# A change to a kernel

A Trainium2 kernel in raw Bass. Each change is traced through the code before it is run; then its result is given, and at the end why.

## The inputs

From the reference program:

~~~python
D_MODEL = 1024
BATCH = 1
SEQ = 256
DEPTH = 2
DEC_BATCH = 8
DEC_SEQ = 4
PAST_LEN = 256
PAGE_SIZE = 128
N_HEADS = 8
HEAD_DIM = D_MODEL // N_HEADS
IDX_HEADS = 8
IDX_DIM = 64
IDX_TOPK = 256
IDX_QBLOCK = 64
ATTN_SCALE = HEAD_DIM ** -0.5
ATTN_SPLITS = (N_HEADS * HEAD_DIM,
               2 * N_HEADS * HEAD_DIM,
               3 * N_HEADS * HEAD_DIM,
               3 * N_HEADS * HEAD_DIM + IDX_HEADS * IDX_DIM,
               3 * N_HEADS * HEAD_DIM + IDX_HEADS * IDX_DIM + IDX_DIM)
ATTN_IN = 3 * N_HEADS * HEAD_DIM + IDX_HEADS * IDX_DIM + IDX_DIM + IDX_HEADS
GM_CHUNK = 128
GM_WIDTH = D_MODEL
GM_GROUPS = 8
GM_GROUP_DIM = GM_WIDTH // GM_GROUPS
D_FF = 2816
N_EXPERTS = 8
TOP_K_EXPERTS = 2
D_FF_EXPERT = 3584
N_ATTN_LAYERS = (DEPTH + 1) // 2
N_GMLP_LAYERS = DEPTH // 2
EPS = 1e-6
NEG = -1e30
kernel_name = 'dsa_gmlp_hybrid_step'
~~~

The reference program's inputs, by name, type and shape:

~~~text
x_prompt: float32 [1, 256, 1024]
x_sample: float32 [8, 4, 1024]
cache_k: float32 [1, 20, 128, 8, 128]
cache_v: float32 [1, 20, 128, 8, 128]
cache_kidx: float32 [1, 20, 128, 64]
page_table: int32 [8, 2]
norm_mix: float32 [2, 1024]
norm_ffn: float32 [2, 1024]
attn_w_in: float32 [1, 1024, 3656]
attn_g_q: float32 [1, 128]
attn_g_k: float32 [1, 128]
attn_g_kidx: float32 [1, 64]
attn_w_out: float32 [1, 1024, 1024]
gm_w_in: float32 [1, 1024, 2048]
gm_ln_g: float32 [1, 1024]
gm_ln_b: float32 [1, 1024]
gm_w_s: float32 [1, 8, 128, 128]
gm_b_s: float32 [1, 8, 128]
gm_w_out: float32 [1, 1024, 1024]
ffn_w_gate: float32 [1, 1024, 2816]
ffn_w_up: float32 [1, 1024, 2816]
ffn_w_down: float32 [1, 2816, 1024]
moe_w_router: float32 [1, 1024, 8]
moe_w_gate: float32 [1, 8, 1024, 3584]
moe_w_up: float32 [1, 8, 1024, 3584]
moe_w_down: float32 [1, 8, 3584, 1024]
~~~

## The kernel

This version passes the check below. Parts that the changes do not touch are left out, as marked.

~~~python
import itertools
from contextlib import ExitStack
import concourse.bass as bass
from concourse import mybir
from concourse.alu_op_type import AluOpType as ALU
F32 = mybir.dt.float32
F32R = mybir.dt.float32r
I32 = mybir.dt.int32
ACT = mybir.ActivationFunctionType
AX = mybir.AxisListType
P = 128
D = 1024
# ... lines 13 to 18 left out
H, HD = 8, 128
# ... lines 20 to 26 left out
E = 8
# ... lines 28 to 30 left out
RING = 7
# ... lines 32 to 35 left out
SCALE = HD ** -0.5
MAXBLK = (T + P - 1) // P
ITEMS = E * MAXBLK
FAR = 1000.0
V_AT = 11
HP = P // 2
QU = 4
WRING = 4
NQ = NSEQ // 4
WD = 3
OW = 3
GATE, UP, DOWN = range(3)
HALF = SLOT // 2
BODY = []
for _c in range(1, NCH + 1):
    BODY += [(GATE, _c), (UP, _c), (DOWN, _c - 1)]
LAST = BODY[:-3] + BODY[-1:]
PRO = [(GATE, 0), (UP, 0)]
PER_ITEM = len(BODY)
HI = 2 * PER_ITEM
HPRO = 2 * len(PRO)
NH = 3
U0 = 2 * RING
class Bank:
    def __init__(self, banks, full, freed):
        self.banks, self.full_sem, self.freed_sem = banks, full, freed
        self.order, self.index = [], {}
    def add(self, name, consumer):
        self.index[name] = len(self.order)
        self.order.append(consumer)
    def ap(self, name):
        return self.banks[self.index[name] % len(self.banks)]
    def full(self, name):
        return self.full_sem, self.index[name] + 1
    def freed(self, name):
        n = self.index[name]
        who = self.order[n]
        return self.freed_sem[who], self.order[:n + 1].count(who)
    def free_sem(self, name):
        return self.freed_sem[self.order[self.index[name]]]
    def room(self, engine, name):
        n = self.index[name] - len(self.banks)
        if n >= 0:
            who = self.order[n]
            engine.wait_ge(self.freed_sem[who], self.order[:n + 1].count(who))
def build(nc, a, out):
    ctx = ExitStack()
    def sem(name):
        return ctx.enter_context(nc.semaphore(name))
    def sb(name, shape, dt=F32, stack=None):
        return (stack or ctx).enter_context(nc.sbuf_tensor(name, shape, dt))
    def both(name, shape, stack=None):
        with ExitStack() as under:
            bits12 = sb(name + "_r", shape, F32R, stack=under)
        return sb(name, shape, stack=stack), bits12
    rings = [both(f"ring{i}", [P, SLOT]) for i in range(RING - 1)]
    idx = ExitStack()
    qiz = sb("qiz", [P, IH, T], stack=idx)
    qix = sb("qix", [P, NSEQ, IH, TS], stack=idx)
    kisq = sb("kisq", [P, T], stack=idx)
    rls = sb("rls", [P, 2, WS], stack=idx)
    selm4 = sb("selm4", [P, 2, NS, IH], stack=idx)
    idx.close()
    assert IH * T + NSEQ * NS + T + 2 * WS + 2 * NS * IH <= SLOT
    rings += [both(f"ring{RING - 1}", [P, SLOT])]
    ring, ring_r = zip(*rings)
    ident = sb("ident", [P, P])
    ones = sb("ones", [P, P])
    under = ExitStack()
    hs = sb("hs", [P, KD, NS], stack=under)
    under.close()
    upper = sb("upper", [P, P])
    iota = sb("iota", [P, P])
    epst = sb("epst", [P, 1])
    sum4 = sb("sum4", [P, NS])
    trunk = ExitStack()
    xT = sb("xT", [P, KD, T], stack=trunk)
    hT, hT_r = both("hT", [P, KD, T], trunk)
    bmask = sb("bmask", [NS, NSEQ], stack=trunk)
    rep4 = sb("rep4", [TS, NS], stack=trunk)
    gT = sb("gT", [P, 35], stack=trunk)
    rt = sb("rt", [P, T], stack=trunk)
    rk = sb("rk", [P, 4], stack=trunk)
    early = ExitStack()
    hE, hE_r = both("hE", [P, KD, T], early)
    SEL0 = NS // 2
    under = ExitStack()
    pair_pad = sb("pair_pad", [P, SEL0 + H * NS], stack=under)
    under.close()
    vmask3 = sb("vmask3", [NS, TS, NSEQ], stack=early)
    vmask = sb("vmask", [NS, TS], stack=early)
    rep8 = sb("rep8", [IH, P], stack=early)
    small = sb("small", [35, P], stack=early)
    assert TS * NSEQ + TS + 4 + 2 * P >= SEL0 + H * NS
    selm = sb("selm", [P, 2, NS], stack=early)
    rep32 = sb("rep32", [NS, P], stack=early)
    wi = sb("wi", [P, 2, IH], stack=early)
    wiT = sb("wiT", [IH, NS], stack=early)
    selw = sb("selw", [P, 2, NS], stack=early)
    kiT = sb("kiT", [P, T], stack=early)
    kitok = sb("kitok", [P, 3, ID], stack=early)
    sc0 = sb("sc0", [P, P], stack=early)
    sc1 = sb("sc1", [P, NP], stack=early)
    scs = sb("scs", [NS, WS], stack=early)
    m8 = sb("m8", [P, 8], stack=early)
    madd_s = sb("madd_s", [NS, PAST + NS], stack=early)
    madd_t = sb("madd_t", [NS, TS], stack=early)
    maddr = sb("maddr", [P, PAST + NS], stack=early)
    big, big_r = both("big", [P, 6 * CH], early)
    rl = big[:].rearrange("p (g c) -> p g c", g=6)
    ktok = big[:].rearrange("p (m c) -> p m c", m=3)
    kieps = big[:, KD * T:KD * T + T]
    xin = ktok
    hN = big[:, 0:KD * T].rearrange("p (k t) -> p k t", k=KD)
    so_rows = big[:, 0:2 * P]
    own = big[0:NS, CH + H * NS:CH + 2 * H * NS]
    stat = big[:, 2 * CH:3 * CH].rearrange("p (a b c) -> p a b c", a=PAGES, b=NSEQ)
    under = ExitStack()
    so_sb = sb("so_sb", [P, 2, D], stack=under)
    under.close()
    qT = sb("qT", [P, H, T], stack=early)
    kT = sb("kT", [P, H, T], stack=early)
    sq2 = sb("sq2", [P, 2, T], stack=early)
    rt2 = sb("rt2", [P, 2, T], stack=early)
    qkv = ExitStack()
    wde = sb("wde", [P, WRING, 1024], F32R, stack=qkv)
    qkv.close()
    KT = sb("KT", [P, 2, H, P], stack=early)
    sm = sb("sm", [P, 2, CH], stack=early)
    st = sb("st", [P, 4, 8], stack=early)
    PT = sb("PT", [P, 2, CH], stack=early)
    pt_i = sb("pt_i", [1, NSEQ * PAGES], I32, stack=early)
    under = ExitStack()
    tok = sb("tok", [P, 3, D], stack=under)
    qz = sb("qz", [P, H * NSEQ, NS], stack=under)
# ... lines 171 to 176 stand in the diff
    hL, hL_r = both("hL", [P, KD, T], dense)
    ffn = ExitStack()
    hh = sb("hh", [P, NFB, T], F32R, stack=ffn)
    hhl, hhl_r = both("hhl", [P, NFB, T], ffn)
    sg = sb("sg", [P, 2, T], stack=ffn)
    hU = sb("hU", [P, KD, T], F32R, stack=ffn)
    usq = sg
    oh, ol = hh[:, 0:H, :], hhl_r[:, 0:H, :]
    woh = hh[:, H:NFB, :].rearrange("p f t -> p (f t)")[:, 0:OW * 1024].rearrange("p (n c) -> p n c", n=OW)
    ffn.close()
    gm = ExitStack()
    gv = sb("gv", [P, 3, D], stack=gm)
    gu = sb("gu", [P, KD, T], stack=gm)
    lng = sb("lng", [NS, D], stack=gm)
    gvo = sb("gvo", [NS, D], stack=gm)
    lnrow = sb("lnrow", [8, P], stack=gm)
    lnT = sb("lnT", [P, 8], stack=gm)
    lnb = sb("lnb", [P, D], stack=gm)
    wsr = sb("wsr", [P, 8, P], stack=gm)
    wsT = sb("wsT", [P, 8, P], stack=gm)
    wsS = sb("wsS", [NS, 8, NS], stack=gm)
    wst4 = sb("wst4", [NS, 8, TS], stack=gm)
    bsb = sb("bsb", [P, 8, P], stack=gm)
    bn = sb("bn", [P, 3, 12], stack=gm)
    mv = sb("mv", [P, 3, 4], stack=gm)
    gm.close()
    dense.close()
    trunk.close()
    moe = ExitStack()
    wqh = sb("wqh", [P, NH, HALF], F32R, stack=moe)
    assert NH * HALF >= 2 * KD * T + 1024
    htok = sb("htok", [P, 5, D], F32R, stack=moe)
    sel = sb("sel", [P, 3, E], stack=moe)
    slot_of = sb("slot_of", [P, 3, ITEMS + 1], stack=moe)
    comb = sb("comb", [P, 3, ITEMS + 1], stack=moe)
    cnt_i = sb("cnt_i", [1, 1], I32, stack=moe)
    pick = sb("pick", [P, 3, P], F32R, stack=moe)
    pickT = sb("pickT", [P, 3 * P], F32R, stack=moe)
    under = ExitStack()
    squares = sb("squares", [P, 3, CH], stack=under)
    under.close()
    xgh = sb("xgh", [P, KD, P], F32R, stack=moe)
    xgl = sb("xgl", [P, KD, P], F32R, stack=moe)
    under = ExitStack()
    first_hi = sb("first_hi", [P, HALF], F32R, stack=under)
    under.close()
    assert HALF == 2 * D
    ysb, ysbh = both("ysbh", [P, D], moe)
    xgr, ysbl = both("ysbl", [P, D], moe)
    heTh = sb("heTh", [P, CH], F32R, stack=moe)
    route = ExitStack()
    lg = sb("lg", [P, 3, 2 * E], stack=route)
    wk = sb("wk", [P, 3, 2 * E], stack=route)
    r8 = sb("r8", [P, 3, 8], stack=route)
    l8 = sb("l8", [P, 3, 8], stack=route)
    ex = sb("ex", [P, 3, E], stack=route)
    cden = sb("cden", [P, 3, 4], stack=route)
    pos = sb("pos", [P, 3, E], stack=route)
    cnt = sb("cnt", [P, 8], stack=route)
    route.close()
    heTl = sb("heTl", [P, CH], F32R, stack=moe)
    he = sb("he", [P, CH], stack=moe)
    xtok = sb("xtok", [P, 3, D], stack=moe)
    router_only = ExitStack()
    sb("first_lo", [P, HALF], F32R, stack=router_only)
    uT = sb("uT", [P, KD, T], stack=router_only)
    wr = sb("wr", [P, KD, E], stack=router_only)
    wrg = sb("wrg", [P, KD, NS], stack=router_only)
    lgT = sb("lgT", [P, T], stack=router_only)
    router_only.close()
    wql = sb("wql", [P, NH, HALF], F32R, stack=moe)
    empty = sb("empty", [ITEMS, P, 2], I32, stack=moe)
    entry = sb("entry", [P, 3, 2, 2], I32, stack=moe)
    flat = sb("flat", [P, 3, E], stack=moe)
    ahead = sb("ahead", [P, 3, E], stack=moe)
    mine = sb("mine", [P, 3, 2, 2, E], stack=moe)
    first = sb("first", [P, 3, E], stack=moe)
    row_at = sb("row_at", [P, 3, 2], I32, stack=moe)
    slots_from = sb("slots_from", [P, 2], I32, stack=moe)
    slots_to = sb("slots_to", [P, 2], I32, stack=moe)
# ... lines 257 to 263 left out
    a_full, a_act, a_dve = sem("a_full"), sem("a_act"), sem("a_dve")
# ... lines 265 to 275 left out
    const, zeros, chain, achain, pchain = (sem(n) for n in ("const", "zeros", "chain", "achain", "pchain"))
    sq_act, sq_dve, root, h_ready = (sem(n) for n in ("sq_act", "sq_dve", "root", "h_ready"))
    par_ok, kisq_ok, kiroot, kiT_ok, kip2_ok, kieps_ok = (sem(n) for n in ("par_ok", "kisq_ok", "kiroot", "kiT_ok", "kip2_ok", "kieps_ok"))
# ... lines 279 to 434 left out
        last = min(4 * i + 3, NFB - 1)
# ... lines 436 to 445 left out
    early = {RING - 1: 0, RING: 1, RING + 1: RING - 1}
    def stream_slot(n):
        return early.get(n, n % RING)
# ... lines 449 to 638 left out
    def _(pool):
        done = [0]
        def link(ins):
            done[0] += 1
            ins.then_inc(pchain, 1)
            pool.wait_ge(pchain, done[0])
# ... lines 645 to 689 left out
        nc.gpsimd.tensor_copy(qz[:, :, 0:TS].rearrange("p (h b) t -> p h b t", h=H),
                              qT[:, :, NP:T].rearrange("p h (b t) -> p h b t", t=TS)).then_inc(qz_ok, 1)
# ... lines 692 to 712 left out
        last = nc.gpsimd.memset(htok[2 * NS:P, 4, :].bitcast(F32), 0.0)
# ... lines 714 to 758 left out
        def two(dst, a_, b_, op):
            link(nc.gpsimd.tensor_tensor(dst, a_, b_, op))
# ... lines 761 to 773 left out
        two(mine[:, :, 0, 0, :], ahead[:], chosen, ALU.mult)
        two(mine[:, :, 1, 0, :], chosen, mine[:, :, 0, 0, :], ALU.subtract)
        pool.wait_ge(comb_ok, 1)
        for choice in range(2):
            two(mine[:, :, choice, 1, :], mine[:, :, choice, 0, :], weight, ALU.mult)
            two(mine[:, :, choice, 0, :], mine[:, :, choice, 0, :], first[:], ALU.mult)
        parts = mine[:].rearrange("p m c k e -> p (m c k) e")
        for n in (4, 2, 1):
            two(parts[:, :, 0:n], parts[:, :, 0:n], parts[:, :, n:2 * n], ALU.add)
        nc.gpsimd.tensor_copy(row_at[:], mine[:, :, :, 0, 0])
        link(nc.gpsimd.tensor_copy(entry[:, :, :, 1].bitcast(F32), mine[:, :, :, 1, 0]))
# ... lines 785 to 801 left out
        def look_up(dst, item, landed):
            pool.sem_inc(looks, 1)
            pool.dma_start(dst[:], slots_of_item[bass.ds(item, 1), :, :].rearrange("o p c -> (o p) c"))\
# ... lines 805 to 829 left out
    def _(act):
        nonlocal N_STORED
        done = [0]
        def link(ins):
            done[0] += 1
            ins.then_inc(achain, 1)
            act.wait_ge(achain, done[0])
        def copy(dst, src):
            return nc.scalar.activation(dst, src, ACT.Copy)
        def store(dst, src):
            nonlocal N_STORED
            N_STORED += 1
            act.dma_start(dst, src).then_inc(stored, 16)
# ... lines 843 to 860 left out
        nc.scalar.activation(rk[0:1, 3:4], epst[0:1, 0:1], ACT.Copy)
        def raw_heads(n, name, chunks, dst):
            for m in chunks:
                act.wait_ge(*A.freed((name, m)))
                nc.scalar.activation(dst[:, m, :], xT[:, m, :], ACT.Copy, scale=gT[:, 8 * n + m:8 * n + m + 1])\
# ... lines 866 to 871 left out
        for c in range(0, KD, 2):
            act.wait_ge(*of_xt(c).full(("xt", c)))
            bank = of_xt(c).ap(("xt", c))[:, 0:T]
            nc.scalar.activation(hE[:, c, :], bank, ACT.Copy, scale=gT[:, c:c + 1]).then_inc(hg_act, 1)
# ... lines 876 to 880 left out
        nc.scalar.activation(rk[0:1, 3:4], epst[0:1, 0:1], ACT.Sqrt)
# ... lines 882 to 888 left out
        def take_qi(p):
            act.wait_ge(*A.full(("qi", p)))
            bank = A.ap(("qi", p))
            for j in range(2):
                h, r = 2 * p + j, slice(ID * j, ID * j + ID)
# ... lines 894 to 935 left out
        for n in range(17):
# ... lines 937 to 942 left out
            if n and n % 2 == 0:
# ... lines 944 to 947 left out
                nc.scalar.activation(rt2[:, j % 2, :], B.ap(("qkn", j))[:, 0:T], ACT.Sqrt, bias=epst[:, 0:1],
# ... lines 949 to 982 left out
        def take_unit(u):
            act.wait_ge(*A.full(("o", u)))
            mine, i = unit_heads[u], unit_tile[u]
            nh = len(mine)
            copy(hT[:, mine[0]:mine[0] + nh, P * i:P * i + P],
# ... lines 988 to 1033 left out
        nc.scalar.activation(rk[0:1, 3:4], epst[0:1, 0:1], ACT.Sqrt)
# ... lines 1035 to 1051 left out
        for c in range(KD):
            last = nc.scalar.activation(hs[:, c, :], xT[:, c, NP:T], ACT.Copy, scale=gT[:, 16 + c:17 + c])
        last.then_inc(hs_ok, 1)
        nc.scalar.activation(rk[0:1, 3:4], epst[0:1, 0:1], ACT.Sqrt)
# ... lines 1056 to 1066 left out
        nc.scalar.activation(rk[:, 0:2], sums[:, T:T + 2 * E:E], ACT.Sqrt, bias=epst[:, 0:1], scale=1.0 / D)
        nc.scalar.activation(rk[0:NS, 2:3], sums[0:NS, T + 2 * E:T + 2 * E + 1], ACT.Sqrt, bias=epst[0:NS, 0:1],
# ... lines 1069 to 1081 left out
        for half in range(2):
            heads_before(GV0 + QU * half + QU + WD)
            for m in range(3):
# ... lines 1085 to 1087 left out
                nc.scalar.activation(gv[0:r, m, CH * half:CH * half + CH], A.ap(("gv", m, half))[0:r, :], ACT.Gelu,
                                     scale=rk[0:r, m:m + 1]).then_inc(a_act, 1)
# ... lines 1090 to 1115 left out
        for m in range(KD):
# ... lines 1117 to 1123 left out
            nc.scalar.activation(uT[:, m, :], xT[:, m, :], ACT.Copy, scale=gT[:, 24 + m:25 + m]).then_inc(uT_ok, 1)
# ... lines 1125 to 1151 left out
        def take_heT(i, c, dst):
            act.wait_ge(t_full, i * NCH + (c + 1))
            copy(dst, banks[6][:]).then_inc(heTh_ok, 1)
# ... lines 1155 to 1174 left out
        def act_body(i, tiles):
# ... lines 1176 to 1201 left out
            for half in range(2):
                part = slice(CH * half, CH * half + CH)
# ... lines 1204 to 1216 left out
        for k in range(4):
            m, part = k % 2, slice(CH * (k // 2), CH * (k // 2) + CH)
# ... lines 1219 to 1223 left out
    @block.vector
    def _(dve):
        v = nc.vector
        done = [0]
        def link(ins):
            done[0] += 1
            ins.then_inc(chain, 1)
            dve.wait_ge(chain, done[0])
        split, turned = [F0], [KD]
        def tails_before(stop):
            while split[0] < stop:
                n = split[0]
                dve.wait_ge(d_head, n + 1)
                v.tensor_tensor(in_tile(n, ring_r), in_tile(n), its_heads(n).bitcast(F32), ALU.subtract)\
                 .then_inc(d_tail, 1)
                split[0] += 1
        def h_tail_of(c):
            turned[0] += 1
            dve.wait_ge(h_head, turned[0])
            v.tensor_tensor(hL_r[:, c, :], hL[:, c, :], hT_r[:, c, :].bitcast(F32), ALU.subtract).then_inc(h_tail, 1)
        def raw_tail(n, m, heads):
            turned[0] += 1
            dve.wait_ge(h_head, turned[0])
            v.scalar_tensor_tensor(out=hL_r[:, m, :], in0=xT[:, m, :], scalar=gT[:, 8 * n + m:8 * n + m + 1],
                                   in1=heads[:, m, :].bitcast(F32), op0=ALU.mult, op1=ALU.subtract).then_inc(h_tail, 1)
            k = KD * (n - 1) + m
            dve.wait_ge(usq_ok, k + 1)
            if m == 0:
                v.tensor_copy(rt[:], usq[:, 0, :]).then_inc(usum_ok, 1)
            else:
                dve.wait_ge(usum_ok, k)
                v.tensor_tensor(rt[:], rt[:], usq[:, m % 2, :], ALU.add).then_inc(usum_ok, 1)
        start_counters(dve, q_tail)
        v.memset(ones[:], 1.0).then_inc(ones_ok, 1)
        v.memset(xin[:, 2, :], 0.0).then_inc(x_zero, 1)
        dve.wait_ge(mix_full, 1)
        v.tensor_copy(gT[:, 0:KD], B.ap(("xt", 1))[:, 400:400 + KD]).then_inc(mix_ok0, 1)
        dve.wait_ge(mix_ok0, 1)
        for c in range(1, KD, 2):
            dve.wait_ge(*of_xt(c).full(("xt", c)))
            bank = of_xt(c).ap(("xt", c))[:, 0:T]
            v.tensor_scalar(hE[:, c, :], bank, gT[:, c:c + 1], None, ALU.mult).then_inc(hg_dve, 1)
            v.tensor_copy(xT[:, c, :], bank).then_inc(of_xt(c).free_sem(("xt", c)), 1)
        dve.wait_ge(const, 2)
        link(v.tensor_reduce(sum4[:], ident[:].rearrange("p (j i) -> p i j", j=4), AX.X, ALU.add))
        link(v.tensor_reduce(selm[:], selm4[:], AX.X, ALU.add))
        link(v.tensor_reduce(vmask[:], vmask3[:], AX.X, ALU.add))
        link(v.tensor_scalar(madd_t[:], vmask[:], 1.0, -NEG, ALU.subtract, ALU.mult))
        dve.wait_ge(sq_act, 2)
        link(v.tensor_tensor(hT[:, 0:4, :], hT[:, 0:4, :], hT[:, 4:8, :], ALU.add))
        link(v.tensor_tensor(hT[:, 0:2, :], hT[:, 0:2, :], hT[:, 2:4, :], ALU.add))
        v.tensor_tensor(hT[:, 0, :], hT[:, 0, :], hT[:, 1, :], ALU.add).then_inc(sq_dve, 1)
        def take_qi(p):
            dve.wait_ge(*A.full(("qi", p)))
            bank = A.ap(("qi", p))
            for j in range(2):
                h, r = 2 * p + j, slice(ID * j, ID * j + ID)
                v.tensor_copy(qiz[r, h, :], bank[r, 0:T])
                last = v.tensor_copy(qix[r, :, h, :], bank[r, NP:T].rearrange("p (b t) -> p b t", t=TS))
            last.then_inc(a_dve, 1)
        dve.wait_ge(*B.freed(("ssq", 0)))
        v.scalar_tensor_tensor(out=kieps[:], in0=rt[:], scalar=EPS * P, in1=rt[:], op0=ALU.mult, op1=ALU.mult)\
         .then_inc(kieps_ok, 1)
        dve.wait_ge(kieps_ok, 1)
        link(v.reciprocal(rt[:], rt[:]))
        dve.wait_ge(hg_act, KD // 2)
        for c in range(KD):
            v.tensor_tensor(hN[:, c, :], hE[:, c, :], rt[:], ALU.mult).then_inc(h_ready, 1)
        dve.wait_ge(zeros, 1)
        take_qi(1)
        take_qi(3)
        dve.wait_ge(h_ready, KD)
        v.tensor_copy(hs[:], hN[:, :, NP:T]).then_inc(hs_ok, 1)
        dve.wait_ge(*B.full("ki"))
        v.tensor_scalar(sc1[0:IH, :], B.ap("ki")[ID:SMALLW, 0:NP], IH ** -0.5, None, ALU.mult)
        v.tensor_scalar(wiT[:], B.ap("ki")[ID:SMALLW, NP:T], IH ** -0.5, None, ALU.mult).then_inc(wi_ok, 1)
        for c in range(KD):
            dve.wait_ge(h_head, c + 1)
            v.tensor_tensor(hE_r[:, c, :], hN[:, c, :], hT_r[:, c, :].bitcast(F32), ALU.subtract).then_inc(h_tail, 1)
        dve.wait_ge(*B.freed("kissq"))
# ... lines 1304 to 1311 stand in the diff
        last.then_inc(b_dve, 1)
        v.tensor_copy(wi[:], A.ap("wrep")[:, 64:64 + 2 * IH].rearrange("p (m h) -> p m h", m=2))
        v.tensor_tensor(selw[:, 0, :], selm[:, 0, :], A.ap("wrep")[:, 0:NS], ALU.mult)
        v.tensor_tensor(selw[:, 1, :], selm[:, 1, :], A.ap("wrep")[:, 0:NS], ALU.mult).then_inc(a_dve, 1)
        def take_sample_scores():
            dve.wait_ge(*B.full("isel"))
            v.tensor_copy(scs[:], B.ap("isel")[0:NS, 0:WS]).then_inc(b_dve, 1)
            dve.wait_ge(*B.freed("isel"))
            link(v.tensor_tensor(scs[:, PAST:WS], scs[:, PAST:WS], vmask[:], ALU.mult))
            link(v.tensor_tensor(scs[:, PAST:WS], scs[:, PAST:WS], madd_t[:], ALU.add))
        def scores():
            for i, scx in ((0, sc0), (1, sc1)):
                w = P * (i + 1)
                per = CH // w
                for h in range(IH):
                    g, j = (h // per, h % per) if i == 0 else (2 + h // per, h % per)
                    if j == 0:
                        dve.wait_ge(*B.freed(("is", g)))
                    src = rl[:, g, w * j:w * j + w]
                    if h == 0:
                        ins = v.tensor_scalar(scx[:], src, wi[:, i, h:h + 1], None, ALU.mult)
                    else:
                        ins = v.scalar_tensor_tensor(out=scx[:], in0=src, scalar=wi[:, i, h:h + 1], in1=scx[:],
                                                     op0=ALU.mult, op1=ALU.add)
                    if h == IH - 1:
                        ins.then_inc(score_ok, 1)
                        dve.wait_ge(score_ok, i + 1)
                    else:
                        link(ins)
                    if h % 2:
                        yield
        def sample_rounds():
            for r in range(TOPK_S // 8 + 1):
                last = r == TOPK_S // 8
                link(v.max(m8[0:NS, :], scs[:]))
                if last:
                    link(v.memset(m8[0:NS, 1:8], MARK))
                link(v.match_replace(scs[:], m8[0:NS, :], scs[:], MARK))
                yield
            link(v.tensor_scalar(scs[:], scs[:], MARKED, NEG, ALU.is_gt, ALU.mult))
            link(v.tensor_tensor(scs[:, PAST:WS], scs[:, PAST:WS], madd_t[:], ALU.min))
            v.tensor_copy(madd_s[:, 0:PAST], scs[:, 0:PAST])
            link(v.tensor_scalar(scs[:, PAST:WS], scs[:, PAST:WS], NEG, None, ALU.subtract))
            own = madd_s[:, PAST:PAST + NS].rearrange("p (b t) -> p b t", t=TS)
            link(v.tensor_tensor(own, scs[:, PAST:WS].unsqueeze(1).broadcast_to([NS, NSEQ, TS]),
                                 bmask[:].unsqueeze(2).broadcast_to([NS, NSEQ, TS]), ALU.mult))
            v.tensor_scalar(madd_s[:, PAST:PAST + NS], madd_s[:, PAST:PAST + NS], NEG, None, ALU.add).then_inc(mk_ok, 1)
            yield
        def prompt_rounds():
            dve.wait_ge(masked, 1)
            for scx in (sc0, sc1):
                for r in range(TOPK_P // 8):
                    link(v.max(m8[:], scx[:]))
                    link(v.match_replace(scx[:], m8[:], scx[:], MARK))
                    yield
                v.tensor_scalar(scx[:], scx[:], MARKED, NEG, ALU.is_gt, ALU.mult).then_inc(smask_ok, 1)
        samples_choice, prompt_choice = sample_rounds(), itertools.chain(scores(), prompt_rounds())
        for p in range(8):
# ... lines 1370 to 1380 stand in the diff
            for n in (2 * p, 2 * p + 1):
                if 2 <= n <= TOPK_S // 8 + 2:
                    next(samples_choice, None)
                for _ in range(0 if n < 4 else 1 if n < 13 else 2):
                    next(prompt_choice, None)
        for _ in itertools.chain(prompt_choice, samples_choice):
            pass
        for name, dst in (("v", tok), ("kt", ktok)):
            for m in range(3):
                r = ROWS[m]
                dve.wait_ge(*A.full((name, m, 1)))
                v.tensor_copy(dst[0:r, m, CH:D], A.ap((name, m, 1))[0:r, :]).then_inc(a_dve, 1)
        def softmax_in(u, rows, nh, w, bank, mask, freed=a_dve):
            half = sm[0:rows, u % 2, 0:nh * w].rearrange("p (h w) -> p h w", h=nh)
            if u >= 2:
                dve.wait_ge(*A.full(("pt", u - 2) if u - 2 < NU else ("spt", u - 2 - NU)))
            v.tensor_tensor(half, bank[0:rows, 0:nh * w].rearrange("p (h w) -> p h w", h=nh),
                            mask.unsqueeze(1).broadcast_to([rows, nh, w]), ALU.add).then_inc(freed, 1)
            return half
        def softmax_max(u, rows, nh, half, ready):
            dve.wait_ge(*ready)
            link(v.tensor_reduce(st[0:rows, 2 * (u % 2), 4:4 + nh], half, AX.X, ALU.max))
            v.tensor_scalar(st[0:rows, 2 * (u % 2), 0:nh], st[0:rows, 2 * (u % 2), 4:4 + nh], -SCALE, None, ALU.mult)\
             .then_inc(neg_ok, 1)
        def softmax_out(u, rows, nh, w, half):
            dve.wait_ge(exp_ok, u + 1)
            link(v.reciprocal(st[0:rows, 2 * (u % 2) + 1, 4:4 + nh], st[0:rows, 2 * (u % 2) + 1, 0:nh]))
            v.tensor_tensor(half, half, st[0:rows, 2 * (u % 2) + 1, 4:4 + nh].unsqueeze(2).broadcast_to([rows, nh, w]),
                            ALU.mult).then_inc(p_ok, 1)
        def take_kt(n):
            dve.wait_ge(*A.full(("ktr", n, 1)))
            if n >= 2 * PAGES:
                dve.wait_ge(kt_free, n // 2 - 1)
            v.tensor_copy(keys_of(n // 2)[:, 4:8, n % 2, :], A.ap(("ktr", n, 1))[:].rearrange("p (h s) -> p h s", h=4))\
             .then_inc(a_dve, 1)
        def take_quad(i):
            dve.wait_ge(*A.full(("ov", i, 1)))
            v.tensor_copy(so_sb[:, i, CH:D], A.ap(("ov", i, 1))[:]).then_inc(a_dve, 1)
        dve.wait_ge(masked, 2)
        for b in range(NSEQ):
            if b == NU:
                dve.wait_ge(*A.full("mrep"))
                v.tensor_copy(maddr[:], A.ap("mrep")[:, 0:PAST + NS]).then_inc(a_dve, 1)
            if b < NU:
                nh, w = len(unit_heads[b]), P * (unit_tile[b] + 1)
                dve.wait_ge(*A.full(("s", b)))
                half = softmax_in(b, P, nh, w, A.ap(("s", b)), (sc0, sc1)[unit_tile[b]][:])
                softmax_max(b, P, nh, half, A.freed(("s", b)))
            take_kt(2 * b)
            take_kt(2 * b + 1)
            if b < NU:
                softmax_out(b, P, nh, w, half)
        dve.wait_ge(*A.freed("mrep"))
        halves = []
        for g in range(2):
            dve.wait_ge(*B.full(("ss", g)))
            half = softmax_in(NU + g, P, 1, PAST + NS, B.ap(("ss", g)), maddr[:], b_dve)
            softmax_max(NU + g, P, 1, half, B.freed(("ss", g)))
            halves.append(half)
        for g in range(2):
            softmax_out(NU + g, P, 1, PAST + NS, halves[g])
        dve.wait_ge(kv_stored, 16 * 6)
        dve.wait_ge(*A.full(("spt", 1)))
        take_samples(1, v.tensor_copy)
        for i in range(NQ):
            take_quad(i)
        def residual(name, m):
            dve.wait_ge(*A.full((name, m)))
            v.tensor_tensor(xT[:, m, :], xT[:, m, :], A.ap((name, m))[:, 0:T], ALU.add).then_inc(a_dve, 1)
        def out_weights_tail(m):
            dve.wait_ge(wo_head, m)
            v.tensor_tensor(out_tile(m, ring_r), out_tile(m), out_heads(m).bitcast(F32), ALU.subtract).then_inc(wo_tail, 1)
        out_weights_tail(1)
        for c in range(0, H, 2):
            dve.wait_ge(o_head, c + 2)
            v.tensor_tensor(ol[:, c:c + 2, :], hT[:, c:c + 2, :], oh[:, c:c + 2, :].bitcast(F32), ALU.subtract)\
             .then_inc(o_tail, 2)
        out_weights_tail(2)
        for m in range(KD):
            residual("wo", m)
# ... lines 1461 to 1502 left out
        v.reciprocal(rk[:, 0:2], rk[:, 0:2])
        v.reciprocal(rk[0:NS, 2:3], rk[0:NS, 2:3]).then_inc(rk_ok, 1)
# ... lines 1505 to 1508 left out
        v.tensor_tensor(wrg[:, :, 0:E], wr[:], gT[:, 24:32].unsqueeze(2).broadcast_to([P, KD, E]), ALU.mult).then_inc(wrg_ok, 1)
# ... lines 1510 to 1577 left out
        def minus(dst, src, head):
            return v.tensor_tensor(dst, src, head.bitcast(F32), ALU.subtract)
# ... lines 1580 to 1616 left out
        def rows_tail(m, half):
            r, part = ROWS[m], slice(CH * half, CH * half + CH)
# ... lines 1619 to 1669 left out
        def gathered_tails(bank, half, n):
            dve.wait_ge(xgh_ok, n)
            part = slice(4 * half, 4 * half + 4)
# ... lines 1673 to 1694 left out
        def dve_body(i, tiles):
# ... lines 1696 to 1717 left out
            for half in range(2 if last else 0):
                part = slice(CH * half, CH * half + CH)
# ... lines 1720 to 1732 left out
    def _(pe):
# ... lines 1734 to 1783 left out
        def project_tokens_split(name, half, n0, tails, seen=None, between=None):
            for m in range(3):
                A.room(pe, (name, m, half))
            for q in range(QU):
# ... lines 1788 to 1791 left out
                for m in range(2):
                    tokens = slice(P * m, P * m + ROWS[m])
# ... lines 1794 to 1874 left out
        def indexer(n):
# ... lines 1876 to 1913 left out
            if n == V_AT:
                pe.wait_ge(hs_ok, 1)
                for half in range(2):
                    B.room(pe, ("vs", half))
                    weights(("v", half))
                    for c in range(KD):
                        rows = slice(NS * (c % 4), NS * (c % 4) + NS)
# ... lines 1921 to 1923 left out
        def pair_sums(p):
            B.room(pe, ("qkn", p))
            pe.wait_ge(qsq, 2 * p + 2)
            for j in range(2):
                last = mm(B.ap(("qkn", p))[HP * j:HP * j + HP, 0:T], ones[:, 0:HP], sq2[:, j, :], start=True, stop=True,
# ... lines 1929 to 1937 left out
        for m in range(3):
            for half in range(2):
                to_tokens(("kt", m, half), kT, m, half, A.freed(("qk", 15)))
# ... lines 1941 to 1951 left out
        def keys_dot(b):
# ... lines 1953 to 1957 left out
            for h in range(H):
                g, rows, q0 = h // 4, slice(NS * (h % 4), NS * (h % 4) + NS), NS * (NSEQ * h + b) - TS * b
# ... lines 1960 to 1986 left out
        for h in range(H):
            rows = slice(NS * (h % 4), NS * (h % 4) + NS)
            mm(B.ap(("ss", h // 4))[rows, PAST:PAST + NS], qT[:, h, NP:T], kT[:, h, NP:T], start=True, stop=False,
               skip_group_check=True)
        for b in range(NSEQ):
# ... lines 1992 to 1995 left out
            if b < NU:
                A.room(pe, ("s", b))
                w = P * (unit_tile[b] + 1)
                for j, h in enumerate(unit_heads[b]):
                    last = mm(A.ap(("s", b))[:, w * j:w * j + w], qT[:, h, P * unit_tile[b]:P * unit_tile[b] + P],
                              kT[:, h, 0:w], start=True, stop=True)
# ... lines 2002 to 2026 left out
        def values_of_quad(i):
            for g in range(2):
                weights(("vp", 2 * i + g))
            for half in range(2):
                A.room(pe, ("ov", i, half))
                part = slice(CH * half, CH * half + CH)
# ... lines 2033 to 2039 left out
        def heads_of_quad(i):
            final = i == NQ - 1
            for h in range(H):
                if h % 4 == 0:
                    pe.wait_ge(*A.freed(("ov", i, h // 4)))
                rows, c0 = slice(NS * (h % 4), NS * (h % 4) + NS), SEL0 + NS * h - 4 * TS * i
# ... lines 2046 to 2054 left out
        for h in range(H):
            rows = slice(NS * (h % 4), NS * (h % 4) + NS)
# ... lines 2057 to 2089 left out
        for half in range(2):
            for part in range(3):
                for q in range(min(8, NFB - 8 * part) // 2):
                    pe.wait_ge(*its_tails_ready(n))
                    w_h, w_l = its_heads(n), in_tile(n, ring_r)
                    for j in range(2):
# ... lines 2096 to 2098 left out
                        for m in range(4):
                            if f == 0:
                                A.room(pe, ("fd", 4 * half + m))
                            cols_ = slice(P * m, P * m + P)
# ... lines 2103 to 2115 left out
        for half in range(2):
            A.room(pe, ("gvs", half))
            weights(("gv", half))
            for c in range(KD):
                rows = slice(NS * (c % 4), NS * (c % 4) + NS)
# ... lines 2121 to 2155 left out
        def router(chunks):
            for c in chunks:
                pe.wait_ge(*A.freed(("go", c)))
            for c in chunks:
                rows = slice(NS * (c % 4), NS * (c % 4) + NS)
# ... lines 2161 to 2228 left out
        def scatter(k, bank):
            m, half = k % 2, k // 2
            part, left = slice(CH * half, CH * half + CH), pickT[:, P * m:P * m + P]
            mm(bank[:], left, ysbh[:, part], start=True, stop=False)
            mm(bank[:], left, ysbl[:, part], start=False, stop=True).then_inc(sc_full, 1)
        def scatter_samples(half, bank):
            part, left = slice(CH * half, CH * half + CH), pickT[:, NP + NS * (1 - half):NP + NS * (1 - half) + 2 * NS]
            mm(bank[0:2 * NS, :], left, ysbh[:, part], start=(half == 0), stop=False)
            return mm(bank[0:2 * NS, :], left, ysbl[:, part], start=False, stop=(half == 1))
        def half_tile(i, n, kind, c, last_item=False):
# ... lines 2239 to 2241 left out
            if kind != DOWN:
                bank = banks[2 * kind + c % NCH % 2][:]
                for j in range(4):
                    k, part = 4 * h + j, slice(CH * j, CH * j + CH)
# ... lines 2246 to 2248 left out
            else:
# ... lines 2250 to 2253 left out
                for j, k in steps:
                    left = slice(P * (2 * h + j), P * (2 * h + j) + P)
                    first, final = c == 0 and h == 0 and j == 0, c == NCH - 1 and h == 1 and j == 1
                    part = slice(1024 * j + CH * k, 1024 * j + CH * k + CH)
# ... lines 2258 to 2356 left out
~~~

## The check

Each version is built for the chip and then run in the instruction-level simulator with its race detector on. The run must end, and the outputs must be finite and agree with the reference within bounds. A version can fail by a data race, a semaphore race, a deadlock, NaN or inf, wrong values, a read of memory that it has not written, or a refusal by the build. The simulator fills memory that was never written with NaN and refuses most reads of bytes that still belong to an earlier tile. The race detector takes semaphore waits and drains, with what follows from them, as order. Queue order serves between TensorE's matmuls and transposes, except in the row-tile case below; on another engine it does not order a compute instruction's write after an earlier compute instruction's read, whatever the distance. It also counts as data races, when nothing orders them, two engines on one PSUM bank and 32-partition quadrant, reads included; two matmuls from different row tiles of one tiling mode into one bank and quadrant; and two Pool instructions in which different Q7 cores both read or both write the same 16 partitions, the cores being counted from each operand's start partition. A wait on an engine's compute instruction covers its earlier compute instructions. Most reads of SBUF or PSUM bytes last written under another tensor's name are refused, padding included.

## Change 1, to the kernel above

~~~diff
--- before.py
+++ after.py
@@ -171,6 +171,7 @@
     under.close()
     kipT = sb("kipT", [P, NSEQ * PAGES, P], stack=early)
     kip = sb("kip", [P, NSEQ * PAGES, 2, ID], stack=early)
+    gsw = sb("gsw", [P, 2], stack=early)
     early.close()
     dense = ExitStack()
     wd = sb("wd", [P, WD, 1024], F32R, stack=dense)
@@ -1304,8 +1305,11 @@
         v.reciprocal(rt[:], rt[:]).then_inc(kiroot, 1)
         dve.wait_ge(*A.full("wrep"))
         v.tensor_copy(gT[:, KD:35], A.ap("wrep")[:, P + KD:P + 35]).then_inc(par_ok, 1)
+        dve.wait_ge(par_ok, 1)
+        for r in range(0, P, HP):
+            last = v.tensor_copy(gsw[HP - r:P - r, :], gT[r:r + HP, 32:34])
+        link(last)
         dve.wait_ge(kiroot, 1)
-        dve.wait_ge(par_ok, 1)
         for r in range(0, P, ID):
             last = v.scalar_tensor_tensor(out=kiT[r:r + ID, :], in0=B.ap("ki")[0:ID, 0:T], scalar=gT[0:ID, 34:35],
                                           in1=rt[0:ID, :], op0=ALU.mult, op1=ALU.mult)
@@ -1370,11 +1374,12 @@
             dve.wait_ge(*B.freed(("qkn", p)))
             link(v.reciprocal(rt2[:, p % 2, :], rt2[:, p % 2, :]))
             for n in (2 * p, 2 * p + 1):
-                dst, g = (qT, 32) if n < 8 else (kT, 33)
-                root = rt2[HP * (n % 2):HP * (n % 2) + HP, p % 2, :]
+                dst, g = (qT, 0) if n < 8 else (kT, 1)
+                mine = slice(HP * (n % 2), HP * (n % 2) + HP)
                 for r in range(0, P, HP):
+                    gain = gT[mine, 32 + g:33 + g] if r == mine.start else gsw[mine, g:g + 1]
                     last = v.scalar_tensor_tensor(out=dst[r:r + HP, n % 8, :], in0=A.ap(("qk", n))[r:r + HP, 0:T],
-                                                  scalar=gT[r:r + HP, g:g + 1], in1=root, op0=ALU.mult, op1=ALU.mult)
+                                                  scalar=gain, in1=rt2[mine, p % 2, :], op0=ALU.mult, op1=ALU.mult)
                 last.then_inc(a_dve, 1)
             if p == 0:
                 take_sample_scores()
~~~

### Trace

1. The hunks in order.
 - Hunk 1 adds `gsw`, [P, 2] fp32 (8 bytes per partition), as the last tensor of `early`, after `kipT` and `kip`.
 - Hunk 2 moves `dve.wait_ge(par_ok, 1)` up, adds two `tensor_copy` from `gT[:, 32:34]` into `gsw` with the halves exchanged, and closes them with `link(last)`.
 - Hunk 3 changes the scalar of the q/k normalisation to `gT` or `gsw`; `in1` stays the same slice of `rt2`.

2. Values of `gsw`. At r=0, `gsw[64:128] = gT[0:64, 32:34]`; at r=64, `gsw[0:64] = gT[64:128, 32:34]`. For n=0, `mine` is 0:64: r=0 takes `gT[0:64, 32:33]`, and r=64 takes `gsw[0:64, 0:1]`, which is gT rows 64..127. For n=9, `mine` is 64:128 and g=1: r=0 takes `gsw[64:128, 1:2]`, which is gT rows 0..63 of column 33; r=64 takes `gT[64:128, 33:34]`. For n=15 the pattern is that of n=9. The gains equal the old ones.

3. Operand legality. `in0` is PSUM, while scalar and `in1` are SBUF. Before, for n=0 and r=64, the scalar began at 64 and `in1` at 0; now both begin at `mine.start`. The Trainium skill's Vector engine page says the compiler back end compares SBUF start partitions, pointer scalar included, for `scalar_tensor_tensor`, so this moves toward that rule. The copies shift partitions with one input each.

4. Is gT ready before the copies? `par_ok` is incremented by the write of `gT[:, KD:35]`, and the moved wait stands before the copies. `link(last)` increments `chain` and waits on the same running count; the wait on the second copy covers the first. The `kiT` loop still has both its waits, on `kiroot` and `par_ok`. No wait is lost.

5. Where does `gsw` lie? Just before, `under` holds `tok` [P, 3, D], 3·1024·4 = 12288 bytes, and `qz` [P, H * NSEQ, NS], 64·32·4 = 8192 bytes. `under.close()` returns 20480 bytes. Then `kipT` takes 16·128·4 = 8192 bytes and `kip` takes 16·2·64·4 = 8192, ending at offset 16384. `gsw` therefore occupies offsets 16384..16391, while `qz` occupies 12288..20479. The overlap is at qz byte 4096: row 4096/128 = 32, that is h=4, b=0, elements 0 and 1. Before the change nothing in this stretch but qz occupied offsets 16384 to 20479. Since the old region reached 20480, the peak does not grow and space is no issue.

6. Who writes those qz bytes? Pool runs `tensor_copy(qz[:, :, 0:TS]..., qT[:, :, NP:T]...)`, which includes row 32, elements 0..3. Its zeroing of the other columns, or of the whole, is in lines left out. `qz` is a different tensor name over the same bytes.

7. Lifetimes. `gsw` is written once, near `par_ok`, before the loop `for p in range(8)`. Column 0 is read for n=0..7 and column 1 for n=8..15, up to p=7. The Pool copy needs the q heads, which are complete after n=7 (p=3). The data dependency thus lets it run at p=4, while the DVE still reads `gsw[mine, 1:2]` for n=8..15. A Pool wait on all of `qk` 15 would order this copy after the last read; any such wait would be in lines left out. The zeroing, which does not depend on q, is a second writer whose order against the copies into `gsw` is also not shown.

8. Does a printed line close it? The DVE's added lines wait only for `par_ok` and `chain`, both its own increments. No Pool semaphore is waited on between the write of `gsw` and its last read, and the diff changes no Pool line. Nothing printed orders Pool's qz writes against `gsw`, in either direction. If an unseen wait put a qz write strictly between the `gsw` write and a read, the read would be refused as bytes last written under another name; if unordered, it is a data race.

9. Correction to the scope of step 5: overlap with `kip` is none, since `kip` ends exactly where `gsw` starts, and later `dense` tensors come after the early phase. Only qz collides.

10. Weighing. The arithmetic, operand starts and semaphore counts hold. The fault is the placement of `gsw` on top of live `qz` storage, with Pool writing qz while DVE reads the gains. An unordered write/read pair between Pool and DVE is the likeliest first report; a refused stale read comes second. A pass would need unseen Pool waits that put zeroing before and the copy after every `gsw` access.

Verdict before the run: it fails with a data race (chance of passing: 20 in 100).

### Result

The version failed with a data race.

~~~text
RaceCondition: Single-core race (core 0)
WRITE(qz) without proper synchronization with prior op READ(gsw) which is DVE instruction #138, but this WRITE is only synchronized with DVE instructions through #127.
Prior Instruction I-3268 : DVE TensorScalarPtr out=[dt.float32@kT_set+149184:[[2304, 64], [1, 288]]] in=[dt.float32@bank1_set+32768:[[512, 64], [1, 288]], dt.float32@gsw_set+1:[[2, 64], [1, 1]], dt.float32@rt2_set+288:[[576, 64], [1, 288]]] op0=AluOpType.mult reverse0=False op1=AluOpType.mult reverse1=False apply_transpose=False is_tensor_scalar_addr=False is_scalar_tensor_tensor=True is_tensor_tensor_scan=False negate_second_output=False  update:S[a_dve]++1
Current Instruction I-1291 :  PL Memset wait:S[a_act]>=7 out=[dt.float32@qz_set:[[2048, 128], [1, 2048]]] mode=Const constant=0  update:S[pchain]++1
~~~

## Trying a fix

Step 7's second writer is the one reported: Pool's memset over all 2048 `qz` columns, after `a_act` 7, against DVE #138, the n=14, r=64 read of `gsw` column 1; its DVE knowledge ends at #127. The gains need bytes outside `qz`; idle `rk[:, 0:2]` moves no tensor.

~~~diff
--- before.py
+++ after.py
@@ -172,5 +172,4 @@
     kipT = sb("kipT", [P, NSEQ * PAGES, P], stack=early)
     kip = sb("kip", [P, NSEQ * PAGES, 2, ID], stack=early)
-    gsw = sb("gsw", [P, 2], stack=early)
     early.close()
     dense = ExitStack()
@@ -1308,5 +1307,5 @@
         dve.wait_ge(par_ok, 1)
         for r in range(0, P, HP):
-            last = v.tensor_copy(gsw[HP - r:P - r, :], gT[r:r + HP, 32:34])
+            last = v.tensor_copy(rk[HP - r:P - r, 0:2], gT[r:r + HP, 32:34])
         link(last)
         dve.wait_ge(kiroot, 1)
@@ -1378,5 +1377,5 @@
                 mine = slice(HP * (n % 2), HP * (n % 2) + HP)
                 for r in range(0, P, HP):
-                    gain = gT[mine, 32 + g:33 + g] if r == mine.start else gsw[mine, g:g + 1]
+                    gain = gT[mine, 32 + g:33 + g] if r == mine.start else rk[mine, g:g + 1]
                     last = v.scalar_tensor_tensor(out=dst[r:r + HP, n % 8, :], in0=A.ap(("qk", n))[r:r + HP, 0:T],
                                                   scalar=gain, in1=rt2[mine, p % 2, :], op0=ALU.mult, op1=ALU.mult)
~~~

`rk` is in `trunk`, outside `qz`, and the space total returns to the passing kernel's. Its printed early writes touch only `rk[0:1, 3:4]`; the later Sqrt overwrites columns 0 and 1 after attention, likely ordered through `a_dve` and PE. Copies and gains keep their values and start partitions. The main risk is a left-out line using these columns during attention, which looks unlikely. Chance of passing: 88 in 100.

The patched version passed the check.

The run confirms that `rk[:, 0:2]` can hold the exchanged gains without a race; the patched version was not run on a chip. The patch cures the fault: `gsw` and its overlap with `qz` are gone, no wait was added, and the whole aim of the change is kept. That no left-out line uses these columns during attention, and that `a_dve` and PE order the later Sqrt, were guesses at unprinted lines; the pass bears them out only for this program and check.

## Why change 1 failed

The deciding rule is the check's: between engines, only semaphore waits and drains, with what follows from them, count as order. Data dependencies through `qT` bind the later `tensor_copy` into `qz` only behind the q heads (n=0..7), not behind the later `gsw` reads, and they do not bind its zeroing at all. Before the change the DVE's gain reads touched only `gT`, which lies in `trunk`, so the memset had no such reader to wait for.

A chip could be harmed too: the Trainium skill's architecture page calls unsynchronised concurrent access to the same memory a real hazard, and a memset landing before such a read would turn key gains into zero. That outcome was not run.

The trace in hindsight. Step 5 decided it, with the offsets that put `gsw` on `qz` row 32; the recount agrees.

Step 10's "A pass would need" is false: it asks for the zeroing before every `gsw` access, but a zeroing ordered after the last `gsw` read would pass as well. Step 7 worked mainly through the `tensor_copy` and named the zeroing second; the message names the memset. Step 8's "No Pool semaphore is waited on" is unproved, since the incrementer of `masked`, awaited in `prompt_rounds`, is not printed.

The result settles the doubt of steps 7 and 8: the memset has no order after the late `gsw` reads. The refused stale read was only an alternative, not a second fault; in the patched version the gains no longer share bytes with `qz`.

To carry over. When a tensor that is written once is added after a closed overlay such as `under`, add up its byte offset and check it against every overlay tensor, then confirm that each overlay access to the shared bytes, read or write, is ordered before the new tensor's first write or after its last read, and that any overlay read ordered after it follows a fresh overlay write of those bytes.
